# A change to a kernel

A Trainium2 kernel in Tile. Each change is traced through the code before it is run; then its result is given, and at the end why.

## The inputs

From the reference program:

~~~python
D_MODEL = 1024
BATCH = 1
SEQ = 256
DEPTH = 1
CONV_DIM = 512
CONV_GROUPS = 8
CONV_K = 3
HGRN_HEADS = 4
HGRN_DK = 128
HGRN_DV = 128
HGRN_FDIM = HGRN_HEADS * HGRN_DK
HGRN_VDIM = HGRN_HEADS * HGRN_DV
CHUNK = 32
N_BRANCH = 2
IN_COL_SIZES = (CONV_DIM, CONV_DIM, CONV_DIM,
                HGRN_FDIM, HGRN_FDIM, HGRN_FDIM, HGRN_VDIM, HGRN_VDIM,
                D_MODEL, D_MODEL)
IN_COLS = 3 * CONV_DIM + 3 * HGRN_FDIM + 2 * HGRN_VDIM + N_BRANCH * D_MODEL
N_EXPERTS = 32
TOP_K = 4
D_FF = D_MODEL
SWIGLU_ALPHA = 1.702
SWIGLU_LIMIT = 7.0
MOE_BLOCK = 256
DN_ALPHA = (2.0 * DEPTH) ** 0.25
DN_BETA = (8.0 * DEPTH) ** -0.25
LN_EPS = 1e-5
RMS_EPS = 1e-6
kernel_name = "hybrid_conv_hgrn2_moe_deepnorm_encoder"
_drawn_inputs = setup_inputs
def setup_inputs(seed: int = 0) -> dict:
    key = jax.random.key(seed)
    ks = jax.random.split(key, 20)
    f32 = jnp.float32
    def nrm(k, shape, s):
        return jax.random.normal(k, shape, f32) * s
    return {
        "x": nrm(ks[0], (BATCH, SEQ, D_MODEL), 1.0),
        "w_in": nrm(ks[1], (DEPTH, D_MODEL, IN_COLS), D_MODEL ** -0.5),
        "conv_w": nrm(ks[2], (DEPTH, CONV_K, CONV_DIM), CONV_K ** -0.5),
        "p_a": nrm(ks[3], (DEPTH, CONV_DIM, D_MODEL), CONV_DIM ** -0.5),
        "hgrn_lb_logits": nrm(ks[4], (2, DEPTH + 1, HGRN_FDIM), 0.3),
        "hgrn_norm_w": 1.0 + nrm(ks[5], (DEPTH, HGRN_VDIM), 0.02),
        "p_b": nrm(ks[6], (DEPTH, HGRN_VDIM, D_MODEL), HGRN_VDIM ** -0.5),
        "w_o": nrm(ks[7], (DEPTH, D_MODEL, D_MODEL), D_MODEL ** -0.5 * DN_BETA),
        "ln1_g": 1.0 + nrm(ks[8], (DEPTH, D_MODEL), 0.02),
        "ln1_b": nrm(ks[9], (DEPTH, D_MODEL), 0.02),
        "w_router": nrm(ks[10], (DEPTH, D_MODEL, N_EXPERTS), D_MODEL ** -0.5),
        "b_router": nrm(ks[11], (DEPTH, N_EXPERTS), 0.01),
        "w1": nrm(ks[12], (DEPTH, N_EXPERTS, D_MODEL, 2 * D_FF), D_MODEL ** -0.5),
        "b1": nrm(ks[13], (DEPTH, N_EXPERTS, 2 * D_FF), 0.01),
        "w2": nrm(ks[14], (DEPTH, N_EXPERTS, D_FF, D_MODEL), D_FF ** -0.5 * DN_BETA),
        "b2": nrm(ks[15], (DEPTH, N_EXPERTS, D_MODEL), 0.01),
        "ln2_g": 1.0 + nrm(ks[16], (DEPTH, D_MODEL), 0.02),
        "ln2_b": nrm(ks[17], (DEPTH, D_MODEL), 0.02),
    }
def setup_inputs(seed=0):
    import zlib
    import numpy as np
    out = dict(_drawn_inputs(seed))
    spreads = {}
    factors = {'hgrn_lb_logits': 5.659,
     'hgrn_norm_w': 8.0,
     'b_router': 3.28,
     'b1': 8.0,
     'b2': 8.0,
     'ln2_g': 2.857,
     'ln2_b': 2.874}
    for name, (base, spread) in spreads.items():
        noise = np.random.default_rng([zlib.crc32(name.encode()), seed]).standard_normal(out[name].shape)
        drawn = base * np.exp(spread * noise) if base else spread * noise
        out[name] = __import__('jax').numpy.asarray(drawn.astype(out[name].dtype))
    for name, factor in factors.items():
        out[name] = (out[name] * factor).astype(out[name].dtype)
    return out
~~~

## The kernel

This version passes the check below. Parts that the changes do not touch are left out, as marked.

~~~python
from contextlib import ExitStack
import concourse.bass as bass
import concourse.tile as tile
from concourse import mybir
from concourse._compat import with_exitstack
from concourse.bass import ds
from concourse.masks import make_identity
F32 = mybir.dt.float32
BF16 = mybir.dt.bfloat16
I32 = mybir.dt.int32
U32 = mybir.dt.uint32
F32R = mybir.dt.float32r
AF = mybir.ActivationFunctionType
OP = mybir.AluOpType
AX = mybir.AxisListType
P = 128
T = 256
NT = T // P
DM = 1024
NK = DM // P
CONV = 512
NH = 4
CH = 32
NCH = T // CH
NE = 32
TOPK = 4
DFF = 1024
CAP = 64
OFF = 1024.0
AHEAD = 400
NA, NB, NC_, ND = 4, 8, 4, 3
DN_ALPHA = 2.0 ** 0.25
LIMIT = 7.0
SW_ALPHA = 1.702
LN_EPS = 1e-5
RMS_EPS = 1e-6
@with_exitstack
def encoder(ctx: ExitStack, tc: tile.TileContext, x, w_in, conv_w, p_a, lbl, norm_w, p_b, w_o, ln1_g, ln1_b,
# ... lines 39 to 44 left out
    mm = nc.tensor.matmul
    H2 = 2 * P
    const = ctx.enter_context(tc.tile_pool(name="const", bufs=1))
    psum = ctx.enter_context(tc.tile_pool(name="psum", bufs=4, space=bass.MemoryType.PSUM))
    chunks_a = ctx.enter_context(tc.tile_pool(name="chunks_a", bufs=NA, side="right"))
    mix_ctx = ExitStack()
    m1 = mix_ctx.enter_context(tc.tile_pool(name="operands", bufs=1))
    sp = mix_ctx.enter_context(tc.tile_pool(name="split", bufs=3))
    m2_ctx = ExitStack()
    mp = m2_ctx.enter_context(tc.tile_pool(name="mixer", bufs=1))
    hg_ctx = ExitStack()
    hp = hg_ctx.enter_context(tc.tile_pool(name="hgrn", bufs=1, side="right"))
    def bank(tag, name):
        return psum.tile([P, 512], F32, name=name, tag=tag)
    def rows_chunk(src, k, pool=chunks_a, cuts=1):
        ck = pool.tile([P, 2048], F32, name="ck")
        if k == 1:
            nc.sync.dma_start(ck, src)
            return ck
        v, src = ck.rearrange("p (k f) -> p k f", k=k), src.rearrange("(k p) f -> p k f", p=P)
        for i in range(cuts):
            ks = slice(i * k // cuts, (i + 1) * k // cuts)
            nc.sync.dma_start(v[:, ks], src[:, ks])
        return v
    xs = const.tile([P, NT, DM], F32, name="xs")
    nc.sync.dma_start(xs[:, 0, :], x[0:P, :])
    nc.sync.dma_start(xs[:, 1, :], x[P:T, :])
    xh = m1.tile([P, NK, T], F32R, name="xh", tag="xh")
    xl = m1.tile([P, NK, T], F32R, name="xl", tag="xl")
    yah = m1.tile([P, 4, T], F32R, name="yah", tag="yah")
    yal = m1.tile([P, 4, T], F32R, name="yal", tag="yal")
    ybh = m1.tile([P, 4, T], F32R, name="ybh", tag="ybh")
    ybl = m1.tile([P, 4, T], F32R, name="ybl", tag="ybl")
    NR = 64
    rows = mp.tile([NR, P], F32, name="rows")
# ... lines 80 to 86 left out
    ident = const.tile([P, P], F32, name="ident")
    make_identity(nc, ident)
    mhalf = const.tile([P, 2], F32, name="mhalf")
    nc.vector.memset(mhalf, -0.5)
    for kk in range(NK // 2):
        tp = bank("b" if kk % 2 else "a", "tp")
        tv = tp.rearrange("p (k t) -> p k t", k=2)
        for k2 in range(2):
            for tt in range(NT):
                k = 2 * kk + k2
                nc.tensor.transpose(tv[:, k2, tt * P:(tt + 1) * P], xs[:, tt, k * P:(k + 1) * P], ident)
        ks = slice(2 * kk, 2 * kk + 2)
        nc.scalar.copy(xh[:, ks, :], tv)
        nc.vector.tensor_tensor(xl[:, ks, :], tv, xh[:, ks, :], op=OP.subtract)
    seg = mp.tile([P, 2 * T], F32, name="seg")
    nc.vector.memset(seg, 1.0)
    nc.vector.memset(seg.rearrange("p (c t) -> p c t", t=CH)[:, :, 0:1], 0.0)
    smask_f = mp.tile([P, 2, NT, CH], F32, name="smask_f")
# ... lines 105 to 111 left out
    smask = mp.tile([P, 2, NT, CH], U32, name="smask")
    nc.vector.tensor_copy(smask, smask_f)
    tri = const.tile([P, P], BF16, name="tri")
# ... lines 115 to 119 left out
    ones_sq = const.tile([P, P], BF16, name="ones_sq")
    nc.vector.memset(ones_sq, 1.0)
    iota_e = const.tile([P, NE], F32, name="iota_e")
    nc.gpsimd.iota(iota_e, pattern=[[1, NE]], base=0, channel_multiplier=0, allow_small_or_imprecise_dtypes=True)
    iota_s = const.tile([P, CAP], F32, name="iota_s")
    nc.gpsimd.iota(iota_s, pattern=[[1, CAP]], base=-int(OFF), channel_multiplier=0,
                   allow_small_or_imprecise_dtypes=True)
    ones_row = const.tile([1, P], F32, name="ones_row")
    nc.vector.memset(ones_row, 1.0)
    stack = const.tile([P, NE], F32, name="stack")
# ... lines 130 to 132 left out
    sel = const.tile([96, NE], BF16, name="sel")
# ... lines 134 to 136 left out
    cols = const.tile([P, NR], F32, name="cols")
# ... lines 138 to 142 left out
    lmax = mp.tile([P, 2, NH], F32, name="lmax")
    nc.vector.tensor_max(lmax, lg4[:, :, 0], lg4[:, :, 1])
    lex = mp.tile([P, 2, 2, NH], F32, name="lex")
# ... lines 146 to 148 left out
    lsum = mp.tile([P, 2, NH], F32, name="lsum")
    nc.vector.tensor_add(lsum, lex[:, :, 0], lex[:, :, 1])
    nc.vector.reciprocal(lsum, lsum)
    lb = mp.tile([P, 2, NH], F32, name="lb")
    nc.vector.tensor_mul(lb, lex[:, :, 0], lsum)
    oml = mp.tile([P, 2, NH], F32, name="oml")
    nc.vector.tensor_scalar(oml, lb, -1.0, 1.0, op0=OP.mult, op1=OP.add)
    def mm3(dst, st, mv, start, stop):
        for i, (a, b) in enumerate(((0, 0), (0, 1), (1, 0))):
            mm(dst, st[a], mv[b], start=start and i == 0, stop=stop and i == 2, skip_group_check=True)
    def two_parts(hi, lo, src, eng):
        nc.scalar.copy(hi, src)
        eng.tensor_tensor(lo, src, hi, op=OP.subtract)
    qT = mp.tile([P, NH, T], F32, name="qT", tag="qT")
    gwT = mp.tile([P, NH, T], F32, name="gwT")
    sg = mp.tile([P, 4, 2, 2, T], F32, name="sg")
    vm = hp.tile([P, NT, 2, 4, P], F32, name="vm")
    nc.gpsimd.memset(vm, 0.0)
    dgs = []
    for i in range(2):
        dg = hp.tile([P, NT, P], F32, name=f"dg{i}")
        nc.gpsimd.memset(dg, 0.0)
        dgs.append(dg)
    mxh = mxl = None
    op_, held = [], []
    steps = []
    later = []
    def add_step(src, shape, products, after=None, tiles=None):
        steps.append((src, shape, products, after, tiles))
    parts = {}
    def split(n):
        src, shape, _, _, tiles = steps[n]
        src = src()
        if tiles:
            hi, lo = tiles()
        else:
            hi = sp.tile([P] + shape, F32R, name="hi")
            lo = sp.tile([P] + shape, F32R, name="lo")
        nc.scalar.copy(hi, src)
        (nc.gpsimd if n % 4 == 3 else nc.vector).tensor_tensor(lo, src, hi, op=OP.subtract)
        parts[n] = (hi, lo)
    tasks = []
    def run(first, last):
        for n in range(first, last):
            if n + 2 < len(steps):
                split(n + 2)
            todo, later[:] = later[:], []
            for f in todo:
                f()
            _, _, products, after, _ = steps[n]
            products(parts.pop(n))
            if after:
                later.append(after)
            for t in list(tasks):
                if n >= t[0] and next(t[1], "end") == "end":
                    tasks.remove(t)
    def project(c0, after, natural=False):
        state = {}
        def half(h):
            def src():
                if h == 0:
                    state["ck"] = rows_chunk(w_in[:, c0:c0 + H2], NK, cuts=2 if c0 == 1536 else 1)
                return state["ck"][:, h * 4:h * 4 + 4, :]
            def products(w):
                if h == 0:
                    state["ps"] = bank("a", "pj").rearrange("p (i f) -> p i f", i=2)
                pv = state["ps"]
                for i in range(2):
                    s = slice(i * P, (i + 1) * P)
                    for k4 in range(4):
                        k = h * 4 + k4
                        st, sp_ = h == 0 and i == 0 and k4 == 0, k == NK - 1
                        if natural:
                            mm3(pv[:, i, :], (xh[:, k, s], xl[:, k, s]), (w[0][:, k4, :], w[1][:, k4, :]), st, sp_)
                        else:
                            mm3(pv[:, i, :], (w[0][:, k4, s], w[1][:, k4, s]), (xh[:, k, :], xl[:, k, :]), st, sp_)
            return src, products
        for h in range(2):
            src, products = half(h)
            add_step(src, [4, H2], products, (lambda: after(state["ps"])) if h else None)
    sig, vs, fac = {}, {}, {}
    def got_q(p):
        def f(ps):
            hs = slice(2 * p, 2 * p + 2)
            nc.scalar.activation(qT[:, hs, :], ps, AF.Sigmoid)
            later.append(lambda: nc.vector.tensor_mul(qT[:, hs, :], qT[:, hs, :], ps))
        return f
    def got_f(p, d):
        def f(ps):
            if d == 0:
                sig[p] = hp.tile([P, 2, 2, T], F32, name="s", tag="s", bufs=3)
            nc.scalar.activation(sig[p][:, d], ps, AF.Sigmoid)
        return f
    def got_i(p):
        def f(ps):
            vs[p] = hp.tile([P, NT, 2, P], F32, name="v", bufs=2)
            nc.vector.tensor_copy(vs[p], ps.rearrange("p n (h e) -> p n h e", h=2))
        return f
    def factors(p):
        s = sig[p]
        for d in range(2):
            for h2 in range(2):
                h = 2 * p + h2
                nc.vector.tensor_scalar(s[:, d, h2], s[:, d, h2], oml[:, d, h:h + 1], lb[:, d, h:h + 1], op0=OP.mult,
                                        op1=OP.add)
        yield
        lf = hp.tile([P, 2, 2, T], F32, name="lf")
        nc.scalar.activation(lf, s, AF.Ln)
        kk = hp.tile([P, 2, 2, T], F32, name="kk")
        nc.gpsimd.tensor_scalar(kk, s, -1.0, 1.0, op0=OP.mult, op1=OP.add)
        yield
        b = hp.tile([P, 2, 2 * T], F32, name="b")
        lff = lf.rearrange("p d h t -> p d (h t)")
        nc.vector.tensor_tensor_scan(b[:, 0, :], seg, lff[:, 0, :], 0.0, op0=OP.mult, op1=OP.add)
        nc.vector.tensor_tensor_scan(b[:, 1, ::-1], seg, lff[:, 1, ::-1], 0.0, op0=OP.mult, op1=OP.add)
        yield
        p0, nchk = b.ap[0], 2 * NCH
        b4 = b.rearrange("p d (c t) -> p d c t", t=CH)
        bref = bass.AP(tensor=b.tensor, offset=b.offset + CH // 2 - 1, ap=[p0, [2 * T + 1, 2], [CH, nchk], [0, CH]])
        blast = bass.AP(tensor=b.tensor, offset=b.offset + CH - 1, ap=[p0, [2 * T - CH + 1, 2], [CH, nchk], [0, CH]])
        qt = hp.tile([P, 2, 2, T], F32, name="qt")
        kt = hp.tile([P, 2, 2, T], F32, name="kt")
        kd = hp.tile([P, 2, 2, T], F32, name="kd")
        flat = lambda z: z.rearrange("p d h t -> p (d h t)")
        four = lambda z: z.rearrange("p d h (c t) -> p d (h c) t", t=CH)
        xx = hp.tile([P, 2, 2, T], F32, name="xx", tag="s", bufs=3)
        nc.vector.tensor_tensor(four(xx), b4, bref, op=OP.subtract)
        nc.gpsimd.tensor_tensor(four(kd), blast, b4, op=OP.subtract)
        yield
        qb = qT[:, None, 2 * p:2 * p + 2, :].to_broadcast([P, 2, 2, T])
        nc.scalar.activation(flat(qt), flat(xx), AF.Exp)
        yield
        nc.scalar.activation(flat(kt), flat(xx), AF.Exp, scale=-1.0)
        nc.vector.tensor_mul(qt, qt, qb)
        yield
        nc.scalar.activation(flat(kd), flat(kd), AF.Exp)
        nc.vector.tensor_mul(kt, kt, kk)
        yield
        eb, qp = lf, xx
        nc.scalar.activation(flat(eb), b.rearrange("p d t -> p (d t)"), AF.Exp)
        nc.gpsimd.tensor_tensor(kd, kd, kk, op=OP.mult)
        yield
        nc.gpsimd.tensor_tensor(qp, eb, qb, op=OP.mult)
        for c4 in range(4):
            r = slice(c4 * CH, (c4 + 1) * CH)
            nc.vector.tensor_copy(vm[r, :, :, c4, :], vs[p][r])
        fac[p] = (qt, kt, kd, qp, eb)
        yield
    def head(h):
# ... lines 298 to 301 left out
        for d in range(2):
            for tt in range(NT):
                for c4 in range(4):
                    sl = slice(tt * P + c4 * CH, tt * P + (c4 + 1) * CH)
                    mm(sc[c4 * CH:(c4 + 1) * CH, d, tt, :], kt[:, d, h2, sl], qt[:, d, h2, sl], start=True, stop=True)
        ktp = bank("b", "ktp")
# ... lines 308 to 311 left out
        cf = hp.tile([P, 2, NT, CH], F32, name="cf", bufs=2)
        nc.gpsimd.memset(cf, 0.0)
        yield
        kn = hp.tile([P, 2, NT, P], F32, name="kn", bufs=2)
        nc.scalar.copy(kn, kv4)
        nc.vector.copy_predicated(cf, smask, sc)
        for c4 in range(4):
            r = slice(c4 * CH, (c4 + 1) * CH)
            nc.vector.tensor_add(dg[r, :, r], cf[r, 0], cf[r, 1])
        yield
        S = hp.tile([P, 2, NCH, P], F32, name="S")
        for i in range(2):
            kvp = []
            for d in range(2):
                tt = i if d == 0 else 1 - i
                kvp.append(bank("b", "kvp").rearrange("p (c e) -> p c e", c=4))
                mm(kvp[d], kn[:, d, tt, :], vm[:, tt, h2, :, :], start=True, stop=True)
            yield
            for n in range(4 * i, min(4 * i + 4, NCH - 1)):
                for d in range(2):
                    step = 1 if d == 0 else -1
                    c = (0 if d == 0 else NCH - 1) + step * n
                    if n == 0:
                        nc.vector.tensor_copy(S[:, d, c + step, :], kvp[d][:, c % 4, :])
                    else:
                        last = c * CH + (CH - 1 if d == 0 else 0)
                        nc.vector.scalar_tensor_tensor(S[:, d, c + step, :], S[:, d, c, :],
                                                       eb[:, d, h2, last:last + 1], kvp[d][:, c % 4, :], op0=OP.mult,
# ... lines 340 to 342 left out
        for tt in range(NT):
            mm(o[:, tt, :], dg[:, tt, :], v[:, tt, h2, :], start=True, stop=False, skip_group_check=True)
            todo = [(d, tt * 4 + c4) for d in range(2) for c4 in range(4)
                    if (d, tt * 4 + c4) not in ((0, 0), (1, NCH - 1))]
            for d, c in todo:
                c4 = c % 4
                mm(o[c4 * CH:(c4 + 1) * CH, tt, :], qp[:, d, h2, c * CH:(c + 1) * CH], S[:, d, c, :], start=False,
                   stop=True, skip_group_check=True)
        yield
        yb = hp.tile([P, NT, P], F32, name="yb", bufs=2)
        ss = hp.tile([P, NT], F32, name="ss", bufs=2)
        for tt in range(NT):
# ... lines 355 to 357 left out
        rs = hp.tile([P, NT], F32, name="rs", bufs=2)
        nc.gpsimd.tensor_tensor(rs, ss, mhalf[:, 0:NT], op=OP.pow)
        yield
        for tt in range(NT):
# ... lines 362 to 364 left out
        for tt in range(NT):
# ... lines 366 to 372 left out
    def got_c(p):
        def f(ps):
            cz[p] = (mp.tile([P, 2, T], F32, name="cc"), mp.tile([P, 2, T + 2], F32, name="z"))
            nc.scalar.copy(cz[p][0], ps)
            nc.gpsimd.memset(cz[p][1][:, :, 0:1], 0.0)
            nc.gpsimd.memset(cz[p][1][:, :, T + 1:T + 2], 0.0)
        return f
    def got_h(p):
        def f(ps):
            cc, z = cz[p]
            nc.vector.tensor_mul(z[:, :, 1:T + 1], cc, ps)
            def conv():
                for i in range(2):
                    j = 2 * p + i
                    nc.vector.tensor_scalar(cc[:, i], z[:, i, 0:T], taps[:, 0, j:j + 1], None, op0=OP.mult)
                    for n in (1, 2):
                        nc.vector.scalar_tensor_tensor(cc[:, i], z[:, i, n:n + T], taps[:, n, j:j + 1], cc[:, i],
                                                       op0=OP.mult, op1=OP.add)
            later.append(conv)
        return f
    def got_b(p):
        def f(ps):
            cc, z = cz[p]
            nc.vector.tensor_mul(cc, cc, ps)
            later.append(lambda: two_parts(yah[:, 2 * p:2 * p + 2, :], yal[:, 2 * p:2 * p + 2, :], cc, nc.gpsimd))
        return f
    def got_g(p):
        def f(ps):
            hs = slice(2 * p, 2 * p + 2)
            nc.scalar.activation(gwT[:, hs, :], ps, AF.Sigmoid)
            def silu():
                for i in range(2):
                    h = 2 * p + i
                    nc.vector.scalar_tensor_tensor(gwT[:, h, :], gwT[:, h, :], nw[:, h:h + 1], ps[:, i, :],
                                                   op0=OP.mult, op1=OP.mult)
            later.append(silu)
        return f
    def got_gate(q, i):
        return lambda ps: nc.scalar.activation(sg[:, q, i], ps, AF.Sigmoid)
    wr = const.tile([P, NK, NE], F32, name="wr")
    br_col = mp.tile([NE, 1], F32, name="br_col")
    bsp = const.tile([96, 3 * DM], BF16, name="bsp")
    rrow = const.tile([P, 2, NE], F32, name="rrow")
    def load_small():
        nc.sync.dma_start(wr, w_r.rearrange("(k p) e -> p k e", p=P))
        nc.sync.dma_start(br_col, b_r.rearrange("a e -> e a"))
        yield
    def biases():
        for i, src in enumerate((b1[:, 0:DM], b1[:, DM:2 * DM], b2)):
            bf = mp.tile([96, DM], F32, name="bf", tag="qT")
            dst = bsp[:, i * DM:(i + 1) * DM]
            for r in range(3):
                nc.sync.dma_start(bf[r * NE:(r + 1) * NE, :], src)
            yield
            yield
            nc.scalar.copy(dst, bf)
            yield
            for r in range(1, 3):
                for q in range(r, 3):
                    s = slice(q * NE, (q + 1) * NE)
                    nc.gpsimd.tensor_tensor(bf[s], bf[s], dst[s], op=OP.subtract)
                    yield
                    nc.scalar.copy(dst[s], bf[s])
            yield
    def router_constants():
        gb = cols[:, 32:48].rearrange("p (i k) -> p k i", i=2)
        pe_ = bank("b", "pe_")
        for k in range(NK):
            g = slice(k % 4 * NE, (k % 4 + 1) * NE)
            mm(pe_[g, 0:2], wr[:, k, :], gb[:, k, :], start=k < 4, stop=k >= 4)
        yield
        nc.vector.tensor_tensor(wr, wr, g1c[:, :, None].to_broadcast([P, NK, NE]), op=OP.mult)
        rcol = mp.tile([P, 2], F32, name="rcol")
        nc.vector.tensor_copy(rcol, pe_[:, 0:2])
        nc.vector.tensor_add(rcol[0:NE, 1:2], rcol[0:NE, 1:2], br_col)
        yield
        pr_ = bank("b", "pr_")
        for i in range(2):
            mm(pr_[:, i * NE:(i + 1) * NE], rcol[:, 1 - i:2 - i].to_broadcast([P, P]), stack, start=True, stop=True)
        yield
        nc.vector.tensor_copy(rrow, pr_[:, 0:2 * NE].rearrange("p (i e) -> p i e", i=2))
        yield
    def branch(q, i):
        w, yh, yl = ((p_a, yah, yal), (p_b, ybh, ybl))[i]
        state = {}
        def src():
            if q % 2 == 0:
                branch_ck[i] = rows_chunk(w[:, q // 2 * 512:(q // 2 + 1) * 512], 4)
            return branch_ck[i][:, :, (q % 2) * H2:(q % 2 + 1) * H2]
        def products(wp):
            ps = state["ps"] = bank("a", "ab").rearrange("p (i t) -> p i t", i=2)
            for jj in range(2):
                s = slice(jj * P, (jj + 1) * P)
                for k in range(4):
                    mm3(ps[:, jj, :], (wp[0][:, k, s], wp[1][:, k, s]), (yh[:, k, :], yl[:, k, :]),
                        jj == 0 and k == 0, k == 3)
        def after():
            nc.vector.tensor_mul(sg[:, q, i], sg[:, q, i], state["ps"])
            if i:
                def mix():
                    nc.vector.tensor_tensor(sg[:, q, 0], sg[:, q, 0], sg[:, q, 1], op=OP.add)
                    two_parts(mxh[:, 2 * q:2 * q + 2, :], mxl[:, 2 * q:2 * q + 2, :], sg[:, q, 0], nc.vector)
                mix()
        add_step(src, [4, H2], products, after)
    branch_ck = {}
    def out_step(k):
        def src():
            if k % 2 == 0:
                branch_ck["o"] = rows_chunk(w_o[k * P:(k + 2) * P, :], 2)
            return branch_ck["o"][:, k % 2, :]
        def products(w):
            if k >= 4:
                held.append((k, w))
                return
            if k == 0:
                op_.extend([bank("b", f"op{tt}{i}") for i in range(2)] for tt in range(NT))
            for tt in range(NT):
                for i in range(2):
                    c, s = slice(i * 512, (i + 1) * 512), slice(tt * P, (tt + 1) * P)
                    mm3(op_[tt][i], (mxh[:, k, s], mxl[:, k, s]), (w[0][:, c], w[1][:, c]), k == 0, False)
        tiles = None
        if k >= 6:
            tags = ("yah", "yal") if k == 6 else ("ybh", "ybl")
            tiles = lambda: [m1.tile([P, 1024], F32R, name=f"wo{k}{i}", tag=t) for i, t in enumerate(tags)]
        add_step(src, [1024], products, None, tiles)
    for p in range(2):
        project(1536 + p * H2, got_q(p))
        for d in range(2):
            project(2048 + d * 512 + p * H2, got_f(p, d))
        project(3072 + p * H2, got_i(p), natural=True)
    for p in range(2):
        project(3584 + p * H2, got_g(p))
    for p in range(2):
        project(512 + p * H2, got_c(p))
        project(1024 + p * H2, got_h(p))
        project(p * H2, got_b(p))
    for q in range(4):
        for i in range(2):
            project(4096 + i * DM + q * H2, got_gate(q, i))
    n_in = len(steps)
    for q in range(4):
        for i in range(2):
            branch(q, i)
    n_br = len(steps)
    for k in range(NK):
        out_step(k)
    tasks += [[3, load_small()], [7, factors(0)], [16, head(0)], [18, head(1)], [23, factors(1)], [32, head(2)],
              [34, head(3)], [34, biases()], [44, router_constants()]]
    ENG = {mybir.EngineType.PE, mybir.EngineType.Activation, mybir.EngineType.DVE, mybir.EngineType.Pool}
    with tc.manual_schedule(engines=ENG):
        split(0)
        split(1)
        run(0, n_in)
    hg_ctx.close()
    rt = ctx.enter_context(tc.tile_pool(name="routing", bufs=1, side="right", reuse_waits="tile"))
    chunks_b = ctx.enter_context(tc.tile_pool(name="chunks_b", bufs=NB, side="right", reuse_waits="tile"))
    with tc.manual_schedule(engines=ENG):
        mxh = m1.tile([P, NK, T], F32R, name="mxh", tag="xh")
        mxl = m1.tile([P, NK, T], F32R, name="mxl", tag="xl")
        run(n_in, n_br + 4)
        assert not tasks
    m2_ctx.close()
    chunks_c = ctx.enter_context(tc.tile_pool(name="chunks_c", bufs=NC_, side="right", reuse_waits="tile"))
    run(n_br + 4, n_br + NK)
    def wo_part(tt, i, part):
        c, s = slice(i * 512, (i + 1) * 512), slice(tt * P, (tt + 1) * P)
        for k, w in part:
            mm3(op_[tt][i], (mxh[:, k, s], mxl[:, k, s]), (w[0][:, c], w[1][:, c]), False, k == NK - 1)
    def moe_tile(n):
        shape, dt, bufs = {"g": ([P, 512], F32, 1), "s": ([P, 512], F32, 2), "a": ([P, 512], F32, 1),
                           "aT": ([P, 4, P], F32, 2), "ys": ([P, 2, 512], F32, 1), "gT": ([P, 2, NT, P], F32, 2),
                           "br": ([1, 512], F32, 1), "gated": ([P, NT, 3, CAP], F32, 1), "xg": ([P, NK, 2 * CAP], F32, 2),
                           "oneh": ([P, NT, 2, CAP], F32, 2)}[n]
        return (rt if n in ("xg", "oneh") else ep).tile(shape, dt, name=n, tag=n, bufs=bufs)
    def norm_factors(stats, tag):
        mv = rt.tile([P, 2], F32, name=f"mv{tag}")
        nc.vector.bn_aggr(mv, stats)
        ve = rt.tile([P, 1], F32, name=f"ve{tag}")
        nc.vector.tensor_scalar(ve, mv[:, 1:2], LN_EPS, None, op0=OP.add)
        rs = rt.tile([P, 1], F32, name=f"rs{tag}")
        nc.gpsimd.tensor_tensor(rs, ve, mhalf[:, 0:1], op=OP.pow)
        return mv[:, 0:1], rs
    zn = xs
    msk = rt.tile([P, NT, NE], BF16, name="msk")
    mx = rt.tile([P, NT, 8], F32, name="mx")
    oh = rt.tile([P, NT * TOPK, NE], F32, name="oh")
    pos = const.tile([P, NT, NE], F32, name="pos")
    oneh0 = moe_tile("oneh")
    g0 = [None, None]
    def gather0(tt, ks=range(NK)):
        for k in ks:
            if tt == 0 and k % 4 == 0:
                g0[k // 4] = bank("b", f"g0{k}")
            mm(g0[k // 4][:, k % 4 * P:(k % 4 + 1) * P], zn[:, tt, k * P:(k + 1) * P],
               oneh0[:, tt].rearrange("p e s -> p (e s)"), start=tt == 0 and k % 4 == 0, stop=tt == 1,
               skip_group_check=True)
    def route(tt):
        hT = rt.tile([P, NK, P], F32, name="hT", tag="xg", bufs=2)
        st = rt.tile([P, 2, 6], F32, name=f"st1{tt}")
        for i in range(2):
            s = slice(i * 512, (i + 1) * 512)
            nc.vector.scalar_tensor_tensor(zn[:, tt, s], xs[:, tt, s], DN_ALPHA, op_[tt][i], op0=OP.mult, op1=OP.add)
            if i == 0:
                yield
            tp = bank("a", "htp")
            for k4 in range(4):
                k = i * 4 + k4
                nc.tensor.transpose(tp[:, k4 * P:(k4 + 1) * P], zn[:, tt, k * P:(k + 1) * P], ident)
            nc.scalar.copy(hT[:, i * 4:i * 4 + 4, :], tp.rearrange("p (k t) -> p k t", k=4))
            if i == 0:
                yield
        for i in range(2):
            nc.vector.bn_stats(st[:, i, :], zn[:, tt, i * 512:(i + 1) * 512])
        mu, rs = norm_factors(st, f"1{tt}")
        nm = rt.tile([P, 2], F32, name=f"nm{tt}")
        nc.vector.tensor_scalar(nm[:, 0:1], mu, -1.0, None, op0=OP.mult)
# ... lines 589 to 593 left out
        r4 = rt.tile([P, P], F32, name="r4")
# ... lines 595 to 599 left out
        lg = rt.tile([P, NE], F32, name="lg")
        nc.vector.scalar_tensor_tensor(lg, rrow[:, 1, :], nm[:, 0:1], lp, op0=OP.mult, op1=OP.add)
        nc.vector.scalar_tensor_tensor(lg, lg, rs, rrow[:, 0, :], op0=OP.mult, op1=OP.add)
        for i in range(2):
            s = slice(i * 512, (i + 1) * 512)
            nc.scalar.activation(zn[:, tt, s], zn[:, tt, s], AF.Identity, bias=nm[:, 1:2], scale=rs)
        ix = rt.tile([P, 8], U32, name="ix")
        nc.vector.max(mx[:, tt, :], lg)
        nc.vector.max_index(ix, mx[:, tt, :], lg)
        ixf = rt.tile([P, TOPK], F32, name="ixf")
        nc.vector.tensor_copy(ixf, ix[:, 0:TOPK])
        oht = oh[:, tt * TOPK:(tt + 1) * TOPK, :]
        nc.vector.tensor_tensor(oht, iota_e[:, None, :].to_broadcast([P, TOPK, NE]),
                                ixf[:, :, None].to_broadcast([P, TOPK, NE]), op=OP.is_equal)
        with nc.allow_low_precision("zeros and ones"):
            nc.vector.tensor_reduce(msk[:, tt, :], oht.rearrange("p k e -> p e k"), axis=AX.X, op=OP.add)
        yield
        pp = bank("a", "pp")[:, 0:NE]
        if tt:
            mm(pp, ones_sq, msk[:, 0, :], start=True, stop=False)
        mm(pp, tri, msk[:, tt, :], start=tt == 0, stop=True)
        nc.vector.tensor_copy(pos[:, tt, :], pp)
# ... lines 622 to 624 left out
    with tc.manual_schedule(engines={mybir.EngineType.PE, mybir.EngineType.DVE}):
        r0, r1 = route(0), route(1)
        wo_part(0, 0, held)
        wo_part(0, 1, held[:2])
        next(r0)
        next(r0)
        wo_part(0, 1, held[2:])
        wo_part(1, 0, held[:2])
        next(r0)
        wo_part(1, 0, held[2:3])
        next(r0)
        wo_part(1, 0, held[3:])
        next(r0)
        wo_part(1, 1, held[:3])
        next(r1)
        next(r0)
        wo_part(1, 1, held[3:])
        next(r1)
        gather0(0, range(4))
        next(r1)
        gather0(0, range(4, NK))
        for _ in range(3):
            next(r1)
        gather0(1)
    def gathered(gp, xg, kk):
        for k4 in range(4):
            k = 4 * kk + k4
            src = gp[:, k4 * P:(k4 + 1) * P]
            if kk:
                nc.scalar.activation(xg[:, k, :], src, AF.Identity, bias=b1c[:, k:k + 1], scale=g1c[:, k:k + 1])
            else:
                nc.vector.tensor_scalar(xg[:, k, :], src, g1c[:, k:k + 1], b1c[:, k:k + 1], op0=OP.mult, op1=OP.add)
    mix_ctx.close()
    ep = ctx.enter_context(tc.tile_pool(name="experts", bufs=1, reuse_waits="tile"))
    chunks_d = ctx.enter_context(tc.tile_pool(name="chunks_d", bufs=ND, side="right", reuse_waits="tile"))
    acc = ep.tile([P, NT, DM], F32, name="acc")
# ... lines 661 to 664 left out
    e4 = rt.tile([P, NT, TOPK], F32, name="e4")
    nc.vector.tensor_tensor(e4, mx[:, :, 0:TOPK], mx[:, :, 0:1].to_broadcast([P, NT, TOPK]), op=OP.subtract)
    nc.scalar.activation(e4, e4, AF.Exp)
    s4 = rt.tile([P, NT], F32, name="s4")
# ... lines 669 to 673 left out
    gt = const.tile([P, NT, NE], F32, name="gt")
    nc.vector.tensor_reduce(gt, oh.rearrange("p (n k) e -> p n e k", n=NT), axis=AX.X, op=OP.add)
    gov = const.tile([P, NT, NE], F32, name="gov")
    nc.vector.scalar_tensor_tensor(gov, pos, float(CAP) - OFF, gt, op0=OP.is_ge, op1=OP.mult)
    cnt = bank("a", "cnt")
    for tt in range(NT):
        mm(cnt[0:1, 0:NE], ones_sq[:, 0:1], msk[:, tt, :], start=tt == 0, stop=tt == NT - 1)
    over = rt.tile([1, 2], F32, name="over")
    nc.vector.tensor_reduce(over[:, 0:1], cnt[0:1, 0:NE], axis=AX.X, op=OP.max)
    nc.vector.tensor_scalar(over[:, 1:2], over[:, 0:1], float(CAP), None, op0=OP.is_gt)
    over_i = const.tile([1, 1], I32, name="over_i")
# ... lines 685 to 687 left out
    def slot():
        turn[0] += 1
        return ring[(turn[0] - 1) % len(ring)]
    def load_w1(e, pools=None):
        return [rows_chunk(w1[e, k * P:(k + 1) * P, :], 1, pools.pop(0) if pools else slot()) for k in range(NK)]
    def load_w2(e):
        return [rows_chunk(w2[e, 2 * q * P:(2 * q + 2) * P, :], 2, slot()) for q in range(4)]
    def row_b(cols_, half):
        ps = bank("b", "row_b")
        for k4 in range(4):
            k = half * 4 + k4
            mm(ps[:, k4 * P:(k4 + 1) * P], cols_[:, k:k + 1].to_broadcast([P, P]), ident, start=True, stop=True)
        return ps
    def gather(g):
        es = slice(2 * g, 2 * g + 2)
        oneh = moe_tile("oneh")
        nc.vector.tensor_tensor(oneh, iota_s[:, None, None, :].to_broadcast([P, NT, 2, CAP]),
                                pos[:, :, es, None].to_broadcast([P, NT, 2, CAP]), op=OP.is_equal)
        xg = moe_tile("xg")
        for kk in range(2):
            gp = bank("b", "gthp")
            for k4 in range(4):
                k = 4 * kk + k4
                for tt in range(NT):
                    mm(gp[:, k4 * P:(k4 + 1) * P], zn[:, tt, k * P:(k + 1) * P],
                       oneh[:, tt].rearrange("p e s -> p (e s)"), start=tt == 0, stop=tt == NT - 1)
            gathered(gp, xg, kk)
        return oneh, xg
    def scatter_weights(g, oneh):
        es = slice(2 * g, 2 * g + 2)
        gated = moe_tile("gated")
        nc.vector.tensor_tensor(gated[:, :, 0:2], oneh, gt[:, :, es, None].to_broadcast([P, NT, 2, CAP]), op=OP.mult)
        nc.vector.tensor_copy(gated[:, :, 2], gated[:, :, 0])
        tp = bank("b", "gtp").rearrange("p (o n t) -> p o n t", o=2, n=NT)
        for tt in range(NT):
            for o in range(2):
                nc.tensor.transpose(tp[:, o, tt, :], gated[:, tt, o:o + 2].rearrange("p e s -> p (e s)"), ident)
        gT = moe_tile("gT")
        nc.scalar.copy(gT, tp)
        return gT
    def swiglu(gl, ln):
        g, s, a = moe_tile("g"), moe_tile("s"), moe_tile("a")
        nc.vector.tensor_scalar(g, gl, LIMIT, None, op0=OP.min)
        nc.scalar.activation(s, g, AF.Sigmoid, scale=SW_ALPHA)
        nc.vector.tensor_scalar(a, ln, LIMIT, -LIMIT, op0=OP.min, op1=OP.max)
        nc.gpsimd.tensor_tensor(g, g, s, op=OP.mult)
        nc.vector.scalar_tensor_tensor(a, a, 1.0, g, op0=OP.add, op1=OP.mult)
        return a
    def bias_mm(dst, e, lo, n=512):
        mm(dst, sel[:, e:e + 1].to_broadcast([96, CAP]), bsp[:, lo:lo + n], start=True, stop=False)
    def first_layer(e, xg, c1):
        e2 = e % 2
# ... lines 740 to 743 left out
        for k in range(NK):
            for i in range(2):
                for ct in range(2):
                    lo = i * DFF + ct * 512
                    mm(hb[i][ct * 64:(ct + 1) * 64, :], xg[:, k, e2 * CAP:(e2 + 1) * CAP], c1[k][:, lo:lo + 512],
                       start=False, stop=k == NK - 1)
        a = swiglu(hb[0], hb[1])
        tp = bank("a", "atp")
# ... lines 752 to 756 left out
    def second_bias(e, y):
        for half in range(2):
            ct = half ^ (e % 2)
            bias_mm(y[half][ct * 64:(ct + 1) * 64, :], e, 2 * DFF + half * 512)
    def second_layer(e, y, aT, c2):
        second_bias(e, y)
        for kt in range(NK):
            hh, j = kt // 4, kt % 4
            for half in range(2):
                ct = half ^ (e % 2)
                mm(y[half][ct * 64:(ct + 1) * 64, :], aT[:, j, hh * 64:(hh + 1) * 64],
                   c2[kt // 2][:, kt % 2, half * 512:(half + 1) * 512], start=False, stop=kt == NK - 1)
    def combine(g, y, gT):
        ys = moe_tile("ys")
        for half in range(2):
            nc.scalar.copy(ys[:, half, :], y[half])
        for tt in range(NT):
            for half in range(2):
                cb = bank("b", "cb")
                mm(cb, gT[:, half, tt, :], ys[:, half, :], start=True, stop=True)
                s = slice(half * 512, (half + 1) * 512)
                if g == 0:
                    nc.vector.tensor_copy(acc[:, tt, s], cb)
                else:
                    nc.vector.tensor_add(acc[:, tt, s], acc[:, tt, s], cb)
    LAST = NE // 2 - 1
    for g in range(LAST):
# ... lines 784 to 793 left out
        if g == 4:
            for i in range(2):
                s = slice(i * 512, (i + 1) * 512)
                g_b, b_b = row_b(g1c, i), row_b(b1c, i)
                for tt in range(NT):
# ... lines 799 to 805 left out
    n_early = min(len(early), NK)
    c1b = [rows_chunk(w1[eb_, k * P:(k + 1) * P, :], 1, early.pop(0)) for k in range(n_early)]
    more = nc.values_load(over_i[0:1, 0:1], min_val=0, max_val=1)
    with tc.If(more > 0):
        with tc.For_i(0, NE, 1) as e:
            gcol = ep.tile([P, NT, 1], F32, name="gcol")
            nc.vector.tensor_copy(gcol, gov[:, :, ds(e, 1)])
            def bias(src, lo, dst):
                r = moe_tile("br")
                nc.sync.dma_start(r, src[ds(e, 1), lo:lo + 512])
                mm(dst, ones_row, r, start=True, stop=False)
            for tt in range(NT):
                hT2 = rt.tile([P, NK, P], F32, name="hT2", tag="xg", bufs=2)
                for kk in range(2):
                    tp = bank("b", "rhtp")
                    for k4 in range(4):
                        k = kk * 4 + k4
                        nc.tensor.transpose(tp[:, k4 * P:(k4 + 1) * P], zn[:, tt, k * P:(k + 1) * P], ident)
                    gathered(tp, hT2, kk)
                hb = [bank("a", f"rb{i}") for i in range(4)]
                for i in range(4):
                    bias(b1, i * 512, hb[i])
                for k in range(NK):
                    ck = rows_chunk(w1[ds(e, 1), k * P:(k + 1) * P, :].rearrange("a p f -> (a p) f"), 1)
                    for i in range(4):
                        mm(hb[i], hT2[:, k, :], ck[:, i * 512:(i + 1) * 512], start=False, stop=k == NK - 1)
                aT2 = ep.tile([P, NK, P], F32, name="aT2", tag="ys")
                for ct in range(2):
# ... lines 834 to 841 left out
                for q in range(4):
                    ck = rows_chunk(w2[ds(e, 1), 2 * q * P:(2 * q + 2) * P, :].rearrange("a p f -> (a p) f"), 2)
                    for k2 in range(2):
                        for i in range(2):
                            mm(yb[i], aT2[:, 2 * q + k2, :], ck[:, k2, i * 512:(i + 1) * 512], start=False,
                               stop=q == 3 and k2 == 1)
                for i in range(2):
                    s = slice(i * 512, (i + 1) * 512)
                    nc.vector.scalar_tensor_tensor(acc[:, tt, s], yb[i], gcol[:, tt, :], acc[:, tt, s], op0=OP.mult,
                                                   op1=OP.add)
# ... lines 852 to 857 left out
    CW = 256
    c2b = []
    src = w2[eb_].rearrange("(k p) (h f) -> p k h f", p=P, h=2)
    for c in range(2):
        for kh in range(2):
            ck = slot().tile([P, 2048], F32, name="ck").rearrange("p (k h f) -> p k h f", k=4, h=2)
            for k2 in range(2):
                for half in range(2):
                    k = kh * 4 + k2 * 2
                    nc.sync.dma_start(ck[:, 2 * k2:2 * k2 + 2, half, :],
                                      src[:, k:k + 2, half, c * CW:(c + 1) * CW])
            c2b.append(ck)
    aTa = first_layer(ea, xg, c1a)
    aTb = first_layer(eb_, xg, c1b)
    g2_b, b2_b = (slot().tile([P, 2048], F32, name="ck")[:, 0:DM] for _ in range(2))
# ... lines 873 to 876 left out
    st2 = [ep.tile([P, 4, 6], F32, name=f"st2{tt}") for tt in range(NT)]
    def last_layer(c):
        cs = slice(c * CW, (c + 1) * CW)
        for half in range(2):
            bias_mm(y[half][(1 - half) * 64:(2 - half) * 64, cs], eb_, 2 * DFF + half * 512 + c * CW, CW)
        for kt in range(NK):
            hh, j = kt // 4, kt % 4
            for half in range(2):
                ct = 1 - half
                mm(y[half][ct * 64:(ct + 1) * 64, cs], aTb[:, j, hh * 64:(hh + 1) * 64], c2b[2 * c + kt // 4][:, kt % 4, half, :],
                   start=False, stop=kt == NK - 1)
        ys = ep.tile([P, 2, CW], F32, name="ysc", tag="s", bufs=2)
        nc.scalar.copy(ys[:, 0, :], y[0][:, cs])
        nc.vector.tensor_copy(ys[:, 1, :], y[1][:, cs])
        return ys
    def last_combine(c, ys):
        cs = slice(c * CW, (c + 1) * CW)
        for tt in range(NT):
            cb = bank("b", "cbc").rearrange("p (h f) -> p h f", h=2)
            for half in range(2):
                mm(cb[:, half, :], gT[:, half, tt, :], ys[:, half, :], start=True, stop=True)
            av = acc[:, tt, :].rearrange("p (h f) -> p h f", h=2)[:, :, cs]
            nc.vector.tensor_add(av, av, cb)
            for half in range(2):
                nc.vector.bn_stats(st2[tt][:, 2 * c + half, :], av[:, half, :])
# ... lines 902 to 906 left out
    for tt, i in ((0, 0), (1, 1), (0, 1), (1, 0)):
        mu, rs = fac[tt]
        s = slice(i * 512, (i + 1) * 512)
        z = acc[:, tt, s]
        if (tt, i) == (1, 1):
            nm2 = ep.tile([P, 1], F32, name="nm2")
# ... lines 913 to 915 left out
            nc.gpsimd.tensor_tensor(z, z, b2_b[:, s], op=OP.add)
        else:
            nc.vector.scalar_tensor_tensor(z, z, mu, g2_b[:, s], op0=OP.subtract, op1=OP.mult)
            nc.vector.scalar_tensor_tensor(z, z, rs, b2_b[:, s], op0=OP.mult, op1=OP.add)
        nc.sync.dma_start(out[tt * P:(tt + 1) * P, s], z)
_INS = ["x", "w_in", "conv_w", "p_a", "hgrn_lb_logits", "hgrn_norm_w", "p_b", "w_o", "ln1_g", "ln1_b",
        "w_router", "b_router", "w1", "b1", "w2", "b2", "ln2_g", "ln2_b"]
_OUTS = [((1, 256, 1024), "float32")]
def kernel(**inputs):
# ... lines 925 to 928 left out
    from concourse.bass_utils import run_bass_kernel_spmd as _run
    nc = _bacc.Bacc("TRN2", target_bir_lowering=False, num_devices=1, dynamic_dma_scratch_size=1024)
    arrays, args = {}, []
    for name in _INS:
        a = _np.ascontiguousarray(inputs[name])
        arrays[f"in_{name}_dram"] = a
        args.append(nc.dram_tensor(f"in_{name}_dram", a.shape, _mybir.dt.from_np(a.dtype), kind="ExternalInput").ap())
    for i, (shape, dtype) in enumerate(_OUTS):
        dt = _mybir.dt.from_np(_np.dtype(dtype))
        args.append(nc.dram_tensor(f"out_{i}_dram", shape, dt, kind="ExternalOutput").ap())
# ... lines 939 to 944 left out
~~~

## The check

Each version is built for the chip and then run in the instruction-level simulator with its race detector on. The run must end, and the outputs must be finite and agree with the reference within bounds. A version can fail by a data race, a semaphore race, a deadlock, NaN or inf, wrong values, a read of memory that it has not written, or a refusal by the build. The simulator fills memory that was never written with NaN and refuses most reads of bytes that still belong to an earlier tile. Tile gives a tile its slot at its first write; tiles of one tag take their slots in the order in which the code first writes them, while other ready work may be reordered; a deadlock over slots is found when the kernel is built.

## Change 1, to the kernel above

~~~diff
--- before.py
+++ after.py
@@ -196,12 +196,14 @@
             for f in todo:
                 f()
             _, _, products, after, _ = steps[n]
-            products(parts.pop(n))
-            if after:
-                later.append(after)
-            for t in list(tasks):
-                if n >= t[0] and next(t[1], "end") == "end":
-                    tasks.remove(t)
+            w = parts.pop(n)
+            for i in range(2):
+                products(w, i)
+                if i and after:
+                    later.append(after)
+                for t in list(tasks):
+                    if n + i / 2 >= t[0] and next(t[1], "end") == "end":
+                        tasks.remove(t)
     def project(c0, after, natural=False):
         state = {}
         def half(h):
@@ -209,19 +211,18 @@
                 if h == 0:
                     state["ck"] = rows_chunk(w_in[:, c0:c0 + H2], NK, cuts=2 if c0 == 1536 else 1)
                 return state["ck"][:, h * 4:h * 4 + 4, :]
-            def products(w):
-                if h == 0:
+            def products(w, i):
+                if h == 0 and i == 0:
                     state["ps"] = bank("a", "pj").rearrange("p (i f) -> p i f", i=2)
                 pv = state["ps"]
-                for i in range(2):
-                    s = slice(i * P, (i + 1) * P)
-                    for k4 in range(4):
-                        k = h * 4 + k4
-                        st, sp_ = h == 0 and i == 0 and k4 == 0, k == NK - 1
-                        if natural:
-                            mm3(pv[:, i, :], (xh[:, k, s], xl[:, k, s]), (w[0][:, k4, :], w[1][:, k4, :]), st, sp_)
-                        else:
-                            mm3(pv[:, i, :], (w[0][:, k4, s], w[1][:, k4, s]), (xh[:, k, :], xl[:, k, :]), st, sp_)
+                s = slice(i * P, (i + 1) * P)
+                for k4 in range(4):
+                    k = h * 4 + k4
+                    st, sp_ = h == 0 and i == 0 and k4 == 0, k == NK - 1
+                    if natural:
+                        mm3(pv[:, i, :], (xh[:, k, s], xl[:, k, s]), (w[0][:, k4, :], w[1][:, k4, :]), st, sp_)
+                    else:
+                        mm3(pv[:, i, :], (w[0][:, k4, s], w[1][:, k4, s]), (xh[:, k, :], xl[:, k, :]), st, sp_)
             return src, products
         for h in range(2):
             src, products = half(h)
@@ -459,13 +460,13 @@
             if q % 2 == 0:
                 branch_ck[i] = rows_chunk(w[:, q // 2 * 512:(q // 2 + 1) * 512], 4)
             return branch_ck[i][:, :, (q % 2) * H2:(q % 2 + 1) * H2]
-        def products(wp):
-            ps = state["ps"] = bank("a", "ab").rearrange("p (i t) -> p i t", i=2)
-            for jj in range(2):
-                s = slice(jj * P, (jj + 1) * P)
-                for k in range(4):
-                    mm3(ps[:, jj, :], (wp[0][:, k, s], wp[1][:, k, s]), (yh[:, k, :], yl[:, k, :]),
-                        jj == 0 and k == 0, k == 3)
+        def products(wp, jj):
+            if jj == 0:
+                state["ps"] = bank("a", "ab").rearrange("p (i t) -> p i t", i=2)
+            s = slice(jj * P, (jj + 1) * P)
+            for k in range(4):
+                mm3(state["ps"][:, jj, :], (wp[0][:, k, s], wp[1][:, k, s]), (yh[:, k, :], yl[:, k, :]),
+                    jj == 0 and k == 0, k == 3)
         def after():
             nc.vector.tensor_mul(sg[:, q, i], sg[:, q, i], state["ps"])
             if i:
@@ -480,16 +481,16 @@
             if k % 2 == 0:
                 branch_ck["o"] = rows_chunk(w_o[k * P:(k + 2) * P, :], 2)
             return branch_ck["o"][:, k % 2, :]
-        def products(w):
+        def products(w, tt):
             if k >= 4:
-                held.append((k, w))
+                if tt:
+                    held.append((k, w))
                 return
-            if k == 0:
-                op_.extend([bank("b", f"op{tt}{i}") for i in range(2)] for tt in range(NT))
-            for tt in range(NT):
-                for i in range(2):
-                    c, s = slice(i * 512, (i + 1) * 512), slice(tt * P, (tt + 1) * P)
-                    mm3(op_[tt][i], (mxh[:, k, s], mxl[:, k, s]), (w[0][:, c], w[1][:, c]), k == 0, False)
+            if k == 0 and tt == 0:
+                op_.extend([bank("b", f"op{n}{i}") for i in range(2)] for n in range(NT))
+            for i in range(2):
+                c, s = slice(i * 512, (i + 1) * 512), slice(tt * P, (tt + 1) * P)
+                mm3(op_[tt][i], (mxh[:, k, s], mxl[:, k, s]), (w[0][:, c], w[1][:, c]), k == 0, False)
         tiles = None
         if k >= 6:
             tags = ("yah", "yal") if k == 6 else ("ybh", "ybl")
@@ -500,12 +501,10 @@
         for d in range(2):
             project(2048 + d * 512 + p * H2, got_f(p, d))
         project(3072 + p * H2, got_i(p), natural=True)
-    for p in range(2):
-        project(3584 + p * H2, got_g(p))
-    for p in range(2):
         project(512 + p * H2, got_c(p))
         project(1024 + p * H2, got_h(p))
         project(p * H2, got_b(p))
+        project(3584 + p * H2, got_g(p))
     for q in range(4):
         for i in range(2):
             project(4096 + i * DM + q * H2, got_gate(q, i))
@@ -516,17 +515,18 @@
     n_br = len(steps)
     for k in range(NK):
         out_step(k)
-    tasks += [[3, load_small()], [7, factors(0)], [16, head(0)], [18, head(1)], [23, factors(1)], [32, head(2)],
-              [34, head(3)], [34, biases()], [44, router_constants()]]
+    tasks += [[3, load_small()], [7, factors(0)], [12, head(0)], [13, head(1)], [23, factors(1)], [28, head(2)],
+              [29, head(3)], [34, biases()], [44, router_constants()]]
     ENG = {mybir.EngineType.PE, mybir.EngineType.Activation, mybir.EngineType.DVE, mybir.EngineType.Pool}
     with tc.manual_schedule(engines=ENG):
         split(0)
         split(1)
-        run(0, n_in)
+        run(0, 36)
     hg_ctx.close()
     rt = ctx.enter_context(tc.tile_pool(name="routing", bufs=1, side="right", reuse_waits="tile"))
     chunks_b = ctx.enter_context(tc.tile_pool(name="chunks_b", bufs=NB, side="right", reuse_waits="tile"))
     with tc.manual_schedule(engines=ENG):
+        run(36, n_in)
         mxh = m1.tile([P, NK, T], F32R, name="mxh", tag="xh")
         mxl = m1.tile([P, NK, T], F32R, name="mxl", tag="xl")
         run(n_in, n_br + 4)
~~~

### Trace

1. The diff, in order.
   - `run`: `products(w, i)` is called twice a step. Tasks advance after each call, at times `n + i / 2`; `after` is queued at `i == 1`.
   - `project`, `branch` and `out_step`: the inner loop over `i`, `jj` or `tt` becomes an argument. Tag "a" and "b" banks are affected.
   - Step order: for each `p` it is q, f, f, i, c, h, b, g. The two g projections move.
   - Task starts: heads go from 16, 18, 32, 34 to 12, 13, 28, 29.
   - `run(0, n_in)` becomes `run(0, 36)`, then `hg_ctx.close()`, then `run(36, n_in)` after pools "routing" and "chunks_b" open.

2. Step numbers. Each `project` adds two steps. For p=0: q 0-1, f 2-3 and 4-5, i 6-7, c 8-9, h 10-11, b 12-13, g 14-15. For p=1 the same from 16, with g at 30-31. Gates take 32-47, so `n_in` stays 48; branches are 48-55 and outputs 56-63. The counts agree with the old total.

3. Does the split call change accumulation? In `project` the order stays h=0: i=0, i=1; h=1: i=0, i=1. `st` is true only at `h == 0 and i == 0 and k4 == 0`. The Trainium skill's PSUM page states that such a first matmul clears the bits of the whole bank on the written quadrants, and that later ones overwrite where the bit is clear. Half i=1 therefore starts by overwriting. Task matmuls that now fall between the halves write their own bank tiles, and two live tiles do not share a bank. `branch` keeps `jj == 0 and k == 0`.

4. `out_step`: at k=0, tt=0, `op_` is filled with four "b" banks through a comprehension over `n`, so the argument `tt` is not disturbed. Each bank gets its own start when its `tt` runs. For k>=4, `held.append((k, w))` happens once, under `if tt`. The held list has four entries, as `held[:2]` and `held[2:]` expect.

5. `factors(0)` starts at 7.0. `sig[0]` comes from callbacks of steps 3 and 5, run at the starts of steps 4 and 6. `qT` is written at step 2 and multiplied at step 3. Advance 9, at 11.0, reads `vs[p][r]`; `got_i(0)` ran at the start of step 8. `fac[0]` is set at 11.0 and `head(0)` starts at 12.0. For p=1: f callbacks run at 20 and 22, `vs[1]` at 24, `fac[1]` is set at 27.0, and `head(2)` starts at 28.0. All names exist before use.

6. Single-buffered tiles of `hp`. `factors(1)` first writes `lf` at 23.5. `head(1)` started at 13.0, so it has had 21 advances by then; the old order gave it only six before `lf` was rewritten at step 24. Tag "s" has three slots: s0 at step 4, xx0 at 8.5, s1 at 20, xx1 at 24.5, which takes s0's slot after its readers in `factors(0)`. `vm` is rewritten at 27.0, long after both heads' `kvp` products.

7. Pair order of the heads. The old starts differ by two steps of one advance; the new ones by one step of two advances. The relative order of head(0) and head(1) on every queue is unchanged, including "b" banks and the single `S`. Could DVE, held for `S`, block PE? Main products at step n use `parts` from `split(n)`, issued two steps before. The "a" bank reused is four projections old, with its readers queued earlier. PE reaches the `o` products that release `S`.

8. Does `hg_ctx.close()` come too early? The old head(3) had chances to advance at 34..47, fourteen. The new one has chances at 29.0..35.5, seven steps of two, fourteen. The same number of segments is issued before the close. The callback left in `later` belongs to gate step 35 and writes `sg`, which is in `mp`. `split(36)` and `split(37)` use `sp`. The close gets the same head progress.

9. `cc` and `z`: `got_c(0)` runs at 10, `got_h(0)` at 12, `conv` at 13, `got_b(0)` at 14, `two_parts` at 15. `got_c(1)` at 26 is later than every reader. `biases` starts at 34 in tag "qT", whose last reader is the `qp` product at 27.0; its 22 advances end about 44.5. `router_constants` starts at 44 and ends before the four `op_` banks at 56. `assert not tasks` can hold.

10. The moved g projection: who reads `gwT`? `got_g(0)` writes the sigmoid at the start of step 16 and finishes it in `silu` at the start of step 17. No printed line reads `gwT` after that, so its reader has to be in `head`, whose tail (lines 362-364, 366-372) is left out. By 17.0, head(0) has had ten advances, 12.0..16.5, and head(1) eight. The old order had `silu` at 19, after three advances. A read in segment 10 or earlier of head(0) would therefore precede `silu`, and one before 16.0 would precede the sigmoid too.

11. Which segment reads it? Printed yields end segments at `cf`, `dg`, `kvp` twice, the `o` products and `rs`: six. The tail is at least segment 7. Lines 340-342 and the tail may hold further yields, and are not visible. The question stays open; for p=1 the margins are the same: `silu` at 33.0, ten advances for head(2), eight for head(3).

12. Indirect evidence on head length: the old schedule rewrote `lf` at step 24 while `eb = lf` was head(1)'s decay operand, and head(1) had six advances through step 23. That is consistent with a head of many segments, but proves none. No printed line places the `gwT` read ahead of its writer.

13. Forecast: products, banks, slots, pool close and factor order all close on printed lines. The riskiest access is the `gwT` read in the head tail against `later.append(silu)`; it would give a read of unwritten bytes, or ungated values, if the tail is short. No printed line closes it, and none shows the failure. The balance leans to a pass, with that margin as the main doubt.

Verdict before the run: it passes the check (chance of passing: 62 in 100).

### Result

The version passed the check.

## Why change 1 passed

A near version deadlocked:

~~~text
DeadlockException: Deadlock detected!
Tile bf_1679 (needed by I-1680, InstDMACopy from kernel.py::425) is waiting for a slot of tag 'qT' of pool 'mixer' (bufs=1); all of that tag's slots are held by qT_181.
Tile lf_818 (needed by I-819, InstActivation from kernel.py::256) is waiting for a slot of tag 'lf' (without tag= or offset=, a tile's tag is its name) of pool 'hgrn' (bufs=1); all of that tag's slots are held by lf_487.
Tile ck_1245 (needed by I-1246, InstDMACopy from kernel.py::67) is waiting for a slot of tag 'ck' (without tag= or offset=, a tile's tag is its name) of pool 'chunks_a' (bufs=4); all of that tag's slots are held by ck_1025, ck_1124, ck_822, ck_937.
[cut]
~~~

From that version to this one (the hunks that bear on the fault; 3 others are left out):

~~~diff
--- before.py
+++ after.py
@@ -197,10 +197,12 @@
                 f()
             _, _, products, after, _ = steps[n]
-            products(parts.pop(n))
-            if after:
-                later.append(after)
-            for t in list(tasks):
-                if n >= t[0] and next(t[1], "end") == "end":
-                    tasks.remove(t)
+            w = parts.pop(n)
+            for i in range(2):
+                products(w, i)
+                if i and after:
+                    later.append(after)
+                for t in list(tasks):
+                    if n + i / 2 >= t[0] and next(t[1], "end") == "end":
+                        tasks.remove(t)
     def project(c0, after, natural=False):
         state = {}
@@ -501,10 +502,8 @@
             project(2048 + d * 512 + p * H2, got_f(p, d))
         project(3072 + p * H2, got_i(p), natural=True)
-    for p in range(2):
-        project(3584 + p * H2, got_g(p))
-    for p in range(2):
         project(512 + p * H2, got_c(p))
         project(1024 + p * H2, got_h(p))
         project(p * H2, got_b(p))
+        project(3584 + p * H2, got_g(p))
     for q in range(4):
         for i in range(2):
@@ -517,16 +516,16 @@
     for k in range(NK):
         out_step(k)
-    tasks += [[3, load_small()], [7, factors(0)], [16, head(0)], [18, head(1)], [16, factors(1)], [25, head(2)],
-              [27, head(3)], [34, biases()], [44, router_constants()]]
+    tasks += [[3, load_small()], [7, factors(0)], [12, head(0)], [13, head(1)], [23, factors(1)], [28, head(2)],
+              [29, head(3)], [34, biases()], [44, router_constants()]]
     ENG = {mybir.EngineType.PE, mybir.EngineType.Activation, mybir.EngineType.DVE, mybir.EngineType.Pool}
     with tc.manual_schedule(engines=ENG):
         split(0)
         split(1)
-        run(0, 39)
+        run(0, 36)
     hg_ctx.close()
     rt = ctx.enter_context(tc.tile_pool(name="routing", bufs=1, side="right", reuse_waits="tile"))
     chunks_b = ctx.enter_context(tc.tile_pool(name="chunks_b", bufs=NB, side="right", reuse_waits="tile"))
     with tc.manual_schedule(engines=ENG):
-        run(39, n_in)
+        run(36, n_in)
         mxh = m1.tile([P, NK, T], F32R, name="mxh", tag="xh")
         mxl = m1.tile([P, NK, T], F32R, name="mxl", tag="xl")
~~~

The likeliest place to break was the single-slot tag `lf`. `eb, qp = lf, xx` makes `factors(0)`'s `lf` tile the `eb` that `head(0)` and `head(1)` read in the `S` recurrence. `factors(1)` writes the next `lf` in its second advance, so no `eb` read of either head may wait, itself or through other work in the fixed order, for that write.

In this version `[23, factors(1)]` with half-step advances puts that write at 23.5. `head(0)` starts at 12 and `head(1)` at 13, and both stand earlier in `tasks`. `head(1)` then has 22 chances to advance before the write.

The near version had `[16, factors(1)]` and one advance a step. `lf` came at step 17, after two advances of `head(0)` and none of `head(1)`, which started at 18. Its message says `lf_818` waits for the slot held by `lf_487`, on the activation instruction I-819. Likely, in the manual order, ACT stood at that `Ln` while `head(1)`'s `nc.scalar.copy(kn, kv4)`, which its `eb` reads depend on through `kvp`, was behind it; `head(0)`'s copy is in its second printed segment, ahead of the `Ln`. The `qT` and `ck` waits are likely downstream.

The deciding rule, a slot freed only after its tile's last access while the order is fixed, comes from the message and the code. The build found the cycle, so no program reached a chip. The earlier passing kernel was protected by `[18, head(1)]` against `lf` at step 24.

The trace in hindsight. Step 6 decided it, by comparing the `lf` write with `head(1)`'s progress. Its counts are off by one: "21 advances by then" is 22 chances (13.0 to 23.5, `head(1)` being listed before `factors(1)`), and "only six before `lf` was rewritten at step 24" is seven (18 to 24, same reason). It never framed the risk as a slot deadlock, though its ordering closes it.

Steps 10 to 12 rested on left-out lines. The pass settles that doubt: the `gwT` reader is written after `silu`. Step 7's bank claim rested partly on left-out lines, since the lines that allocate `sc` and `o` are not printed.

To carry over. When task start times or advance rates move in a manually ordered schedule, check that every reader of a one-slot tile, including readers under an alias such as `eb`, is written before the next tile of that tag, or that neither it nor anything it depends on stands behind that tile's waiting write, or behind work that depends on that write, in an engine's fixed order.
